# A change to a kernel

A Trainium2 kernel in raw Bass. Each change is traced through the code before it is run; then its result is given, and at the end why.

## The inputs

From the reference program:

~~~python
D_MODEL = 1024
BATCH = 1
SEQ = 1024
DEPTH = 2
A_HEADS = 8
A_HEAD_DIM = 64
A_WIDTH = A_HEADS * A_HEAD_DIM
IDX_HEADS = 8
IDX_DIM = 64
TOPK_MAX = 256
Q_BLOCK = 128
REL_BUCKETS = 32
REL_MAX_DIST = 128
B_HEADS = 4
B_KEY_DIM = 64
B_VAL_DIM = 128
B_KEY_WIDTH = B_HEADS * B_KEY_DIM
B_VAL_WIDTH = B_HEADS * B_VAL_DIM
GATE_RANK = 16
GATE_NORMALIZER = 16.0
GLA_CHUNK = 64
LRU_WIDTH = D_MODEL
LRU_BLOCKS = 4
LRU_BLOCK_DIM = LRU_WIDTH // LRU_BLOCKS
CONV_WIDTH = 4
LRU_C = 8.0
EPS = 1e-6
N_EVEN = (DEPTH + 1) // 2
N_ODD = DEPTH // 2
EVEN_SPLIT_SIZES = (
    A_WIDTH, A_WIDTH, A_WIDTH, A_WIDTH,
    IDX_HEADS * IDX_DIM, IDX_DIM, IDX_HEADS,
    B_KEY_WIDTH, B_KEY_WIDTH, B_VAL_WIDTH,
    B_VAL_WIDTH, GATE_RANK,
)
EVEN_IN = sum(EVEN_SPLIT_SIZES)
MIX_WIDTH_EVEN = A_WIDTH + B_VAL_WIDTH
kernel_name = "hybrid_dsa_gla_rglru_sandwich"
_drawn_inputs = setup_inputs
def setup_inputs(seed: int = 0) -> dict:
    key = jax.random.key(seed)
    ks = jax.random.split(key, 20)
    f32 = jnp.float32
    def nrm(k, shape, scale):
        return jax.random.normal(k, shape, f32) * scale
    u = jax.random.uniform(ks[16], (N_ODD, LRU_WIDTH), f32, 0.9, 0.999)
    a0 = u ** (1.0 / LRU_C)
    return {
        'x': nrm(ks[0], (BATCH, SEQ, D_MODEL), 1.0),
        'rel_bias': nrm(ks[1], (REL_BUCKETS, A_HEADS), 0.2),
        'pre_norm': 1.0 + nrm(ks[2], (DEPTH, D_MODEL), 0.05),
        'post_norm': 1.0 + nrm(ks[3], (DEPTH, D_MODEL), 0.05),
        'even_w_in': nrm(ks[4], (N_EVEN, D_MODEL, EVEN_IN), D_MODEL ** -0.5),
        'even_gate_w2': nrm(ks[5], (N_EVEN, GATE_RANK, B_KEY_WIDTH), GATE_RANK ** -0.5),
        'even_gate_b2': nrm(ks[6], (N_EVEN, B_KEY_WIDTH), 0.1),
        'even_w_out': nrm(ks[7], (N_EVEN, MIX_WIDTH_EVEN, D_MODEL), MIX_WIDTH_EVEN ** -0.5),
        'odd_w_in': nrm(ks[8], (N_ODD, D_MODEL, 2 * LRU_WIDTH), D_MODEL ** -0.5),
        'odd_conv_w': nrm(ks[9], (N_ODD, CONV_WIDTH, LRU_WIDTH), CONV_WIDTH ** -0.5),
        'odd_conv_b': nrm(ks[10], (N_ODD, LRU_WIDTH), 0.02),
        'odd_w_a': nrm(ks[11], (N_ODD, LRU_BLOCKS, LRU_BLOCK_DIM, LRU_BLOCK_DIM), LRU_BLOCK_DIM ** -0.5),
        'odd_b_a': nrm(ks[12], (N_ODD, LRU_WIDTH), 0.02),
        'odd_w_x': nrm(ks[13], (N_ODD, LRU_BLOCKS, LRU_BLOCK_DIM, LRU_BLOCK_DIM), LRU_BLOCK_DIM ** -0.5),
        'odd_b_x': nrm(ks[14], (N_ODD, LRU_WIDTH), 0.02),
        'odd_lambda': jnp.log(a0) - jnp.log1p(-a0),
        'odd_w_out': nrm(ks[15], (N_ODD, LRU_WIDTH, D_MODEL), LRU_WIDTH ** -0.5),
    }
def setup_inputs(seed=0):
    import zlib
    import numpy as np
    out = dict(_drawn_inputs(seed))
    spreads = {}
    factors = {'rel_bias': 3.087, 'odd_b_a': 22.387, 'odd_b_x': 8.0}
    for name, (base, spread) in spreads.items():
        noise = np.random.default_rng([zlib.crc32(name.encode()), seed]).standard_normal(out[name].shape)
        drawn = base * np.exp(spread * noise) if base else spread * noise
        out[name] = __import__('jax').numpy.asarray(drawn.astype(out[name].dtype))
    for name, factor in factors.items():
        out[name] = (out[name] * factor).astype(out[name].dtype)
    return out
~~~

## The kernel

This version passes the check below. Parts that the changes do not touch are left out, as marked.

~~~python
from contextlib import ExitStack, contextmanager
import itertools
from itertools import zip_longest
import numpy as np
import concourse.bass as bass
from concourse import mybir
F32 = mybir.dt.float32
F32R = mybir.dt.float32r
BF16 = mybir.dt.bfloat16
I32 = mybir.dt.int32
ALU = mybir.AluOpType
ACT = mybir.ActivationFunctionType
P = 128
T = 1024
D = 1024
NT = T // P
KD = D // P
HALF = 512
A_HEADS, A_DIM = 8, 64
PAIRS = A_HEADS // 2
TOPK = 256
B_HEADS, B_KEY, B_VAL = 4, 64, 128
CHUNK = 64
NCH = T // CHUNK
RANK = 16
BUCKETS, MAX_DIST = 32, 128
NEAR = 2 * P
# ... lines 28 to 38 left out
BY_COUNT = len(QBS) - len(SIGNED)
# ... lines 40 to 42 left out
def pieces(w):
    return (1, w) if w <= HALF else (2, w // 2)
# ... lines 45 to 60 left out
def build(nc, x, rel_bias, pre_norm, post_norm, even_w_in, even_gate_w2, gate_b2, even_w_out,
# ... lines 62 to 75 left out
    woH = at("woH", [P, KD, D], F32R, R0)
    woL = at("woL", [P, KD, D], F32R, R0 + 32 * KB)
# ... lines 78 to 116 left out
    gst = at("gst", [P, 2, HALF], F32, R1 + 40 * KB)
    g_sig = at("g_sig", [P, HALF], F32, R1 + 46 * KB)
# ... lines 119 to 153 left out
    pT = at("pT", [P, 2, HALF], F32, R1 + 32 * KB)
    near = at("near", [P, 4, NEAR], F32, R1 + 52 * KB)
    mixT = at("mixT", [P, KD, T], F32, R1)
# ... lines 157 to 161 left out
    msH = at("msH", [P, 2, KD, P], F32R, R2 + 16 * KB)
    msL = at("msL", [P, 2, KD, P], F32R, R2 + 32 * KB)
# ... lines 164 to 205 left out
    ps = ctx.enter_context(nc.psum_tensor("ps", [P, 8, HALF], F32))
# ... lines 207 to 214 left out
    C_AV, C_BV, C_BQK, C_AG, C_BG, C_PAIR, C_WOE, C_ODD, C_WOO = 4, 8, 12, 16, 20, 24, 32, 40, 56
# ... lines 216 to 265 left out
    w_hi, w_lo = sem("w_hi"), sem("w_lo")
# ... lines 267 to 285 left out
    s_full, s_masked, max_ready, exp_done = ([sem(f"{n}{e}") for e in range(2)] for n in ("s_full", "s_masked", "max_ready", "exp_done"))
    turn_full, turn_out, pv_done, out_done = sem("turn_full"), sem("turn_out"), sem("pv_done"), sem("out_done")
    rl_ready, rl_full = sem("rl_ready"), sem("rl_full")
    a_gate_in, a_gate_0_in, a_gated = [sem("a_gate_in0"), sem("a_gate_in1")], sem("a_gate_0_in"), sem("a_gated")
    b_gate_in = [sem(f"b_gate_in{j}") for j in range(KD // 2)]
    g_back_in = [sem("g_back_in0"), sem("g_back_in1")]
    b_turned, b_gated = sem("b_turned"), sem("b_gated")
    ms_first = sem("ms_first")
    row_in, units_begun = sem("row_in"), sem("units_begun")
    ms_hi, ms_lo, mix_full, post_rms, post_done, x1_ready = (sem(n) for n in ("ms_hi", "ms_lo", "mix_full", "post_rms", "post_done", "x1_ready"))
# ... lines 296 to 310 left out
    ODD_BANK = [0, 1, 6, 7]
# ... lines 312 to 317 left out
    ATT_BANK, O_BANK = 2, 4
    S_BANK = [2, 4]
    IX_BANK = [2, 4, 6]
    TURN_BANK = [1, 6]
# ... lines 322 to 327 left out
    NW = PAIRS * NT
    BLOCKS, blocks_of = [], []
    for n in range(NW):
# ... lines 331 to 353 left out
    def _(sp):
        def load_raw(c):
            if c >= 2:
                sp.wait_ge(w_lo, c - 1)
# ... lines 358 to 361 left out
            elif c < C_WOE:
                at_col = (AQ, AK)[c % 2] + (c - C_PAIR) // 2 * P
                src = w_even[:, :, at_col:at_col + P]
            elif c < C_ODD or c >= C_WOO:
                k = c - (C_WOE if c < C_ODD else C_WOO)
                w = even_w_out if c < C_ODD else odd_w_out
                sp.dma_start(raw_row[:, c % 2, :], w[0, k * P:(k + 1) * P, :]).then_inc(raw_in[c % 2], 16)
                return
            else:
                n, m = ODD_SEQ[c - C_ODD]
# ... lines 372 to 400 left out
        for i in range(16):
# ... lines 402 to 406 left out
            sp.dma_start(gate_d[c - C_AG, :, hf * HALF:(hf + 1) * HALF], gst[:, hf, :]).then_inc(gate_out[hf], 16)
# ... lines 408 to 418 left out
        def load_a_gate(p, hf):
            if p == 1:
                sp.wait_ge(mask_ready, len(QBS))
            else:
                sp.wait_ge(out_done, (p - 1) * NT + 4 * (hf + 1))
            cols = slice(hf * HALF, (hf + 1) * HALF)
            sp.dma_start(a_gate[:, cols], gate_d[p, :, cols]).then_inc(a_gate_in[hf], 16)
        def load_b_gate(j):
            sp.dma_start(mixT[:, KD // 2 + j, :], gate_d[KD // 2 + j]).then_inc(b_gate_in[j], 16)
# ... lines 428 to 431 left out
        for hf in range(2):
# ... lines 433 to 438 left out
        for hf in range(2):
# ... lines 440 to 446 left out
        load_raw(C_WOE)
        load_raw(C_WOE + 1)
        load_a_gate(3, 0)
        for e in range(2):
            sp.wait_ge(s_full[e], NT * (PAIRS - 1))
# ... lines 452 to 455 left out
        for i in range(2):
            sp.dma_start(g_back[i][:, :, :], gla_d[i * HALF:(i + 1) * HALF, :].rearrange("(t p) n -> p t n", p=P)).then_inc(g_back_in[i], 16)
        load_raw(C_WOE + 2)
        load_b_gate(1)
        load_raw(C_WOE + 3)
# ... lines 461 to 463 left out
        for k in range(4, KD):
            load_raw(C_WOE + k)
        load_raw(C_ODD)
        load_raw(C_ODD + 1)
        sp.wait_ge(out_done, NW)
        sp.dma_start(wpost[:, :], row(post_norm[0])).then_inc(row_in, 16)
        sp.dma_start(wpre1[:, :], row(pre_norm[1])).then_inc(row_in, 16)
        load_raw(C_ODD + 2)
        load_raw(C_ODD + 3)
# ... lines 473 to 489 left out
        for i in range(4, len(ODD_SEQ)):
# ... lines 491 to 493 left out
            load_raw(C_ODD + i)
# ... lines 495 to 511 left out
    def _(pool):
        def low(c):
            pool.wait_ge(w_hi, c + 1)
            if C_WOE <= c < C_ODD:
                k = c - C_WOE
                pool.tensor_tensor(woL[:, k, :], raw_row[:, c % 2, :], woH[:, k, :].bitcast(F32), ALU.subtract).then_inc(w_lo, 1)
            elif c >= C_WOO:
                k = c - C_WOO
                pool.tensor_tensor(w2oL[k][:, :], raw_row[:, c % 2, :], w2oH[k][:, :].bitcast(F32), ALU.subtract).then_inc(w_lo, 1)
            elif c >= C_ODD:
                s = (c - C_ODD) % 3
                pool.tensor_tensor(w_slot_L[s][:, :, :], raw[:, c % 2, :, :], w_slot_H[s][:, :, :].bitcast(F32), ALU.subtract).then_inc(w_lo, 1)
            else:
                s = dst_slot(c)
                pool.tensor_tensor(wL[:, s, :, :], raw[:, c % 2, :, :], wH[:, s, :, :].bitcast(F32), ALU.subtract).then_inc(w_lo, 1)
# ... lines 527 to 530 left out
        def settle_signs():
            j, b = divmod(next(settles), len(SIGNED))
            w, col = (SIGNED[b] + 1) * P, slice(BY_COUNT + b, BY_COUNT + b + 1)
            up_f, up_i, tried_b = bit_up_f[:, b, :], bit_up_i[:, b, :], tried[:, b:b + 1]
            pool.wait_ge(signs_summed[b], j + 1)
            if j == 0:
# ... lines 537 to 541 left out
                pool.tensor_tensor(cand[:, col], up_i[:, 0:1], rej[:, col], ALU.subtract).then_inc(bit_settled[b], 1)
            else:
                own(pool.tensor_scalar(rej[:, col], cnt[:, col], float(w - 2 * TOPK + 1), up_f[:, j - 1:j], ALU.is_gt, ALU.mult))
                pool.tensor_tensor(cand[:, col], tried_b, rej[:, col], ALU.subtract).then_inc(bit_settled[b], 1)
# ... lines 546 to 563 left out
        pool.tensor_tensor(mxL[:, :, :], rawm[:, :, :], mxH[:, :, :].bitcast(F32), ALU.subtract).then_inc(mixed_lo, 1)
# ... lines 565 to 620 left out
        def near_bias(n, e):
# ... lines 622 to 624 left out
            if e:
                pool.wait_ge(s_masked[0], n + 1)
            elif p:
                pool.wait_ge(s_masked[1], n - NT + 1)
# ... lines 629 to 638 left out
        for a in range(NW + 2):
            if a < NW:
                near_bias(a, 1)
            if a + 1 < NW:
# ... lines 643 to 650 left out
            if 25 <= a < 33:
                low(C_WOE + a - 25)
        for t in range(1, NT):
            if t == 2:
                low(C_ODD)
                low(C_ODD + 1)
            pool.wait_ge(ms_hi, t + 1)
            if t >= 2:
                pool.wait_ge(mix_full, t - 1)
            pool.tensor_tensor(msL[:, t % 2, :, :], mixT[:, :, t * P:(t + 1) * P], msH[:, t % 2, :, :].bitcast(F32),
                               ALU.subtract).then_inc(ms_lo, 1)
        def low_gates(n):
            pool.wait_ge(gw_hi, n + 1)
            pool.tensor_tensor(gwL[:, :, :, :], gw_raw[:, :, :, :], gwH[:, :, :, :].bitcast(F32), ALU.subtract).then_inc(gw_lo, 1)
        for i in range(2, len(ODD_SEQ)):
# ... lines 666 to 669 left out
            low(C_ODD + i)
# ... lines 671 to 673 left out
    def _(act):
        def high(c):
            act.wait_ge(raw_in[c % 2], 16 * (c // 2 + 1))
            if C_WOE <= c < C_ODD or c >= C_WOO:
                k = c - (C_WOE if c < C_ODD else C_WOO)
                if c < C_ODD:
                    act.wait_ge(proj_full, len(PRODUCTS))
                    act.activation(woH[:, k, :], raw_row[:, c % 2, :], ACT.Copy).then_inc(w_hi, 1)
                else:
                    act.wait_ge(gate_full, 4 * LRU_BLOCKS)
                    if k >= 2:
                        act.wait_ge(odd_full, len(ODD_HALVES) - (2 if k == 2 else 0))
                    act.activation(w2oH[k][:, :], raw_row[:, c % 2, :], ACT.Copy).then_inc(w_hi, 1)
                return
            if c >= C_ODD:
                i = c - C_ODD
                if i == 2:
                    act.wait_ge(mix_full, NT)
                if i >= 3:
                    act.wait_ge(odd_full, ODD_HALVES.index((i - 3, 1)) + 1)
                act.activation(w_slot_H[i % 3][:, :, :], raw[:, c % 2, :, :], ACT.Copy).then_inc(w_hi, 1)
                return
            if c >= C_AV:
                act.wait_ge(proj_full, last_product(before_in_slot(c)) + 1)
            act.activation(wH[:, dst_slot(c), :, :], raw[:, c % 2, :, :], ACT.Copy).then_inc(w_hi, 1)
# ... lines 699 to 714 left out
        def high_h(t):
            act.wait_ge(h_turned, t + 1)
            b = S_BANK[t % 2]
            act.activation(hH[:, :, t * P:(t + 1) * P], ps[:, b:b + 2, :].rearrange("p b (k n) -> p (b k) n", n=P),
                           ACT.Copy).then_inc(hh_done, 1)
        def high_mixed():
            act.wait_ge(mixed_in, 32)
            act.wait_ge(mixed_pad, 2)
            act.activation(mxH[:, :, :], rawm[:, :, :], ACT.Copy).then_inc(mixed_hi, 1)
        def high_first(q):
            c, hf = FIRST[q]
            cols = slice(hf * HALF, (hf + 1) * HALF)
            act.wait_ge(proj_full, q + 1)
            if c < C_AV:
                act.wait_ge(h_ready, c + 1)
                act.activation(iqH[:, c, cols], ps[:, q % 2, :], ACT.Copy).then_inc(proj_high, 1)
            else:
                act.activation(iwblr[0:A_HEADS, cols], ps[64:64 + A_HEADS, q % 2, :], ACT.Copy)
                act.activation(iwblr[IW_BLR_AT:IW_BLR_AT + RANK, cols], ps[IW_BLR_AT:IW_BLR_AT + RANK, q % 2, :], ACT.Copy)
                act.activation(ikH[0:64, cols], ps[0:64, q % 2, :], ACT.Copy).then_inc(proj_high, 1)
# ... lines 735 to 740 left out
        high(0)
# ... lines 742 to 745 left out
        high(1)
# ... lines 747 to 749 left out
        high(2)
# ... lines 751 to 754 left out
        high(3)
# ... lines 756 to 758 left out
        for q in range(3, 2 * N_IQ):
            high_first(q)
            if q == 3:
                act.wait_ge(bias_sum, 1)
                act.activation(brow[:, :], ps[0:A_HEADS, 7, 0:3 * P], ACT.Copy).then_inc(bias_row, 1)
                act.wait_ge(bias_row, 1)
                act.dma_start(bias_d, brow[:, :].unsqueeze(1).to_broadcast([A_HEADS, P, 3 * P])).then_inc(bias_out, 16)
            if q == 6:
                high(4)
            if q == 7:
                high(5)
# ... lines 770 to 779 left out
        def values_out(name, s, t):
# ... lines 781 to 783 left out
            act.activation(dst[:, t, s * NEAR:(s + 1) * NEAR], ps[:, q % 2, 0:NEAR], ACT.Copy).then_inc(proj_copied, 1)
        sums = itertools.count()
        def sum_signs():
            s = next(sums)
            j, b = divmod(s, len(SIGNED))
            qb, col = SIGNED[b], slice(BY_COUNT + b, BY_COUNT + b + 1)
# ... lines 790 to 800 left out
        for i, (name, a, b) in enumerate(INDEXED):
# ... lines 802 to 805 left out
            if i in (7, 11):
                high(C_AV + 2 + (i == 11))
        for c in (8, 9):
            high(c)
# ... lines 810 to 813 left out
        for c in (10, 11):
            high(c)
# ... lines 816 to 819 left out
        for c in (12, 13):
            high(c)
        for pr, g_l in ((0, g_a), (1, kdec[:, 1, :])):
            for hf in range(2):
                act.wait_ge(proj_full, nth_product("gate", pr, hf) + 1)
                act.activation(g_l[:, hf * HALF:(hf + 1) * HALF], ps[:, GATE_BANK(pr, hf), :], ACT.Identity,
# ... lines 826 to 851 left out
        for n, i in enumerate(BQK_ORDER):
            for hf in range(2):
                q = nth_product("bqk", i, hf)
                act.wait_ge(proj_full, q + 1)
                act.activation(bqk[:, i, hf * HALF:(hf + 1) * HALF], ps[:, q % 2, :], ACT.Copy).then_inc(proj_copied, 1)
                for m in range(SIGNS_KEYS[2 * n + hf]):
                    sum_signs()
            high(C_BQK + 2 + n)
            if n % 2 == 0:
                exponents(n // 2)
        def keys_out(t):
# ... lines 863 to 865 left out
            act.activation(kn[:, t % 2, :, :], ps[:, O_BANK, NEAR:2 * NEAR].rearrange("p (a n) -> p a n", a=2), ACT.Copy).then_inc(kn_ready, 1)
        def gla_result(u):
# ... lines 868 to 872 left out
            act.activation(g_st[:, u % 2, :].rearrange("p (j e n) -> p e j n", j=2, e=2),
                           ps[:, O_BANK:O_BANK + 2, 0:NEAR].rearrange("p e (j n) -> p e j n", j=2), ACT.Copy)
            for h in range(B_HEADS):
                ins = act.activation(gjunk[:, h, :], ps[:, O_BANK + h % 2, h // 2 * B_VAL:(h // 2 + 1) * B_VAL], ACT.Square,
                                     accum_out=gssq[:, u * B_HEADS + h:u * B_HEADS + h + 1])
            ins.then_inc(o_out, 1)
        for i in range(16):
            c, hf = C_AG + i // 2, i % 2
            q = nth_product("g", c, hf)
            act.wait_ge(proj_full, q + 1)
            if c > C_AG:
                act.wait_ge(gate_out[hf], 16 * (c - C_AG))
            act.activation(gst[:, hf, :], ps[:, q % 2, :], ACT.Copy)
            if i:
                act.wait_ge(silu_done, i)
            else:
                act.wait_ge(decs_ready, 2)
            act.activation(g_sig[:, :], ps[:, q % 2, :], ACT.Sigmoid).then_inc(proj_copied, 1)
            if hf:
                high(c + 2)
            for t in range(NT):
                if i == gla_at(t)[0]:
                    keys_out(t)
            for t in range(NT):
                if i == gla_at(t)[2]:
                    gla_result(t)
            for m in range(SIGNS_GATES[i]):
                sum_signs()
        act.wait_ge(o_out, NT)
        act.activation(grms, gssq, ACT.Sqrt, bias=epst, scale=1.0 / B_VAL).then_inc(gla_root, 1)
        def split_pair(p, f):
            hf, j = divmod(f, 2)
            act.wait_ge(proj_full, nth_product("pair", p, f) + 1)
            if p == 1:
                act.wait_ge(mask_ready, len(QBS))
            if p >= 2:
                for e in range(2):
                    act.wait_ge(s_full[e], NT * (p - 1))
            act.activation(qkH[p % 2][:, j, hf * HALF:(hf + 1) * HALF], ps[:, PAIR_BANK(p, f), :], ACT.Copy,
                           scale=LOGIT_SCALE[j]).then_inc(proj_high, 1)
        def exponent(n, e):
            i, c, w = buffer_of(n, e), column_of(n, e), (n % NT + 1) * P
            act.wait_ge(max_ready[e], n + 1)
            act.activation(prob[:, i, 0:w], prob[:, i, 0:w], ACT.Exp, bias=nmx[:, c:c + 1],
                           accum_out=lsum[:, c:c + 1]).then_inc(exp_done[e], 1)
        def copy_turned(g, e):
            m = BLOCKS[g][2]
            act.wait_ge(turn_full, 2 * g + e + 1)
            if g == 0:
                for t in range(2):
                    act.wait_ge(gla_out[t], 8 * NT)
# ... lines 924 to 940 stand in the diff
                for j in range(2):
                    if a == ended[p - 1, 2 + j] + 1:
                        high(C_PAIR + 2 * p + j)
            if a == 30:
                act.wait_ge(par_in, 16)
# ... lines 946 to 962 stand in the diff
        for t in range(NT + 1):
            if t < NT:
                b = S_BANK[t % 2]
                act.wait_ge(mix_full, t + 1)
                own(act.activation(junk2[:, :].rearrange("p (b w) -> p b w", b=2), ps[:, b:b + 2, :], ACT.Square, accum_out=ssq[:, t:t + 1]))
                root(t, ssq, post_rms)
                if t + 2 < NT:
                    split_mix(t + 2)
                act.wait_ge(x1_ready, t + 1)
                square(t, xt1[:, t % 2, :], ssq, junk2)
                root(t, ssq, rms1_ready)
            if t:
                u = t - 1
                act.wait_ge(h1_turned, u + 1)
                act.activation(h1H[:, :, u * P:(u + 1) * P], ps[:, 6:8, :].rearrange("p b (k n) -> p (b k) n", n=P),
                               ACT.Copy).then_inc(h1h_done, 1)
        act.wait_ge(xr_pad, 1)
        def xr_of(n, j, hf):
            i = odd_half(n, j, hf)
            act.wait_ge(odd_full, i + 1)
            if n and hf == 0:
                act.wait_ge(conv_done, 2 * (n - 1) + j + 1)
            act.activation(xr[:, j, 3 + hf * HALF:3 + (hf + 1) * HALF], ps[:, ODD_BANK[i % 4], :], ACT.Copy).then_inc(xr_ready, 1)
        def xch_of(n, j):
            if n:
                act.wait_ge(gate_full, 4 * n)
            act.wait_ge(conv_done, 2 * n + j + 1)
            act.activation(xcH[:, j, :], xc[:, j, :], ACT.Copy).then_inc(xch_done, 1)
        def gate_weights(n):
            act.wait_ge(gw_in, 32 * n + 32)
            if n:
                act.wait_ge(gate_full, 4 * n)
            act.activation(gwH[:, :, :, :], gw_raw[:, :, :, :], ACT.Copy).then_inc(gw_hi, 1)
        def silu_of(n, j):
            if n:
                act.wait_ge(y_done, 2 * (n - 1) + j + 1)
            for hf in range(2):
                i = odd_half(n, 2 + j, hf)
                act.wait_ge(odd_full, i + 1)
                act.activation(silu_g[:, j, hf * HALF:(hf + 1) * HALF], ps[:, ODD_BANK[i % 4], :], ACT.Sigmoid).then_inc(sgg_done, 1)
        def sigmoids(n):
            for j in range(2):
                if n:
                    act.wait_ge(recurred, 2 * (n - 1) + j + 1)
                for g, dst, bias in ((0, t_r, bias_a), (1, t_i, bias_x)):
                    act.wait_ge(gate_full, 4 * n + 2 * j + g + 1)
                    b = S_BANK[g]
                    act.activation(dst[:, j, :].rearrange("p (b w) -> p b w", b=2), ps[:, b:b + 2, :], ACT.Sigmoid,
# ... lines 1011 to 1021 left out
        def split_y(k):
# ... lines 1023 to 1027 left out
            act.activation(ysH[k][:, :], y[:, k, :], ACT.Copy).then_inc(ys_hi, 1)
        act.wait_ge(lam_3, 1)
        high(C_ODD + 2)
# ... lines 1031 to 1033 left out
        for j in range(2):
            xr_of(0, j, 1)
            high(C_ODD + 3 + j)
        for j in range(2):
            xch_of(0, j)
        for n in range(LRU_BLOCKS):
            if n + 1 < LRU_BLOCKS:
                for j in range(2):
                    for hf in range(2):
                        xr_of(n + 1, j, hf)
                    high(C_ODD + ODD_SEQ.index((n + 1, j)) + 3)
# ... lines 1045 to 1048 left out
            if n + 1 < LRU_BLOCKS:
                silu_of(n, 0)
                high(C_ODD + ODD_SEQ.index((n, 2)) + 3)
# ... lines 1052 to 1055 left out
                if n + 2 < LRU_BLOCKS:
                    high(C_ODD + ODD_SEQ.index((n, 3)) + 3)
        n = LRU_BLOCKS - 1
        for k in range(2):
            high(C_WOO + k)
# ... lines 1061 to 1065 left out
        high(C_WOO + 2)
# ... lines 1067 to 1069 left out
        high(C_WOO + 3)
        high(C_WOO + 4)
        split_y(6)
        high(C_WOO + 5)
        split_y(7)
        for k in range(6, KD):
            high(C_WOO + k)
# ... lines 1077 to 1082 left out
    def _(dve):
# ... lines 1084 to 1094 left out
        def low_h(t):
            dve.wait_ge(hh_done, t + 1)
            b = S_BANK[t % 2]
            toks = slice(t * P, (t + 1) * P)
            dve.tensor_tensor(hL[:, :, toks], ps[:, b:b + 2, :].rearrange("p b (k n) -> p (b k) n", n=P),
                              hH[:, :, toks].bitcast(F32), ALU.subtract).then_inc(hl_done, 1)
        def low_first(q):
            c, hf = FIRST[q]
            cols = slice(hf * HALF, (hf + 1) * HALF)
            dve.wait_ge(proj_high, q + 1)
            if c < C_AV:
                dve.wait_ge(h_ready, c + 5)
                dve.tensor_tensor(iqL[:, c, cols], ps[:, q % 2, :], iqH[:, c, cols].bitcast(F32), ALU.subtract).then_inc(proj_free, 1)
            else:
                dve.tensor_tensor(ikL[0:64, cols], ps[0:64, q % 2, :], ikH[0:64, cols].bitcast(F32), ALU.subtract).then_inc(proj_free, 1)
# ... lines 1110 to 1144 left out
        def settle(i):
            cols = slice(0, BY_COUNT)
            dve.wait_ge(dve_step, steps.n)
            own(dve.tensor_scalar(rej[:, cols], cnt[:, cols], float(TOPK), float(1 << (BITS - 1 - i)), ALU.is_lt, ALU.mult))
            if i < BITS - 1:
                own(dve.scalar_tensor_tensor(cand[:, cols], cand[:, cols], 1 << (BITS - 2 - i), rej[:, cols],
                                             ALU.bitwise_xor, ALU.bitwise_xor))
            else:
                own(dve.tensor_tensor(cand[:, cols], cand[:, cols], rej[:, cols], ALU.bitwise_xor))
        def gates_summed(pr):
            dve.wait_ge(ln_ready, pr + 1)
            g_l, g_n = ((g_a, g_n0), (kdec[:, 1, :], g_n1))[pr]
            own(dve.scalar_tensor_tensor(g_l[:, :], g_l[:, :], 0.0, g_n[:, :], ALU.min, ALU.subtract))
# ... lines 1158 to 1160 left out
            last = gc[:, :, CHUNK - 1:CHUNK].to_broadcast([P, NCH, CHUNK])
            dve.tensor_tensor(g_d[:, :].rearrange("p (c n) -> p c n", n=CHUNK), gc, last, ALU.subtract).then_inc(cum_ready, 1)
# ... lines 1163 to 1202 left out
        counted = slice(0, BY_COUNT)
# ... lines 1204 to 1221 left out
        def settle_ties(b):
            qb, col = SIGNED[b], slice(BY_COUNT + b, BY_COUNT + b + 1)
# ... lines 1224 to 1260 left out
        def low_pair_result(p, f):
            hf, j = divmod(f, 2)
            cols = slice(hf * HALF, (hf + 1) * HALF)
            dve.wait_ge(proj_high, 2 * N_IQ + 4 * p + f + 1)
            dve.scalar_tensor_tensor(qkL[p % 2][:, j, cols], ps[:, PAIR_BANK(p, f), :], LOGIT_SCALE[j], qkH[p % 2][:, j, cols].bitcast(F32),
                                     ALU.mult, ALU.subtract).then_inc(proj_free, 1)
        def masked(n, e):
# ... lines 1268 to 1270 left out
            b = S_BANK[e]
            dve.wait_ge(s_full[e], n + 1)
# ... lines 1273 to 1275 left out
            dve.tensor_tensor_reduce(out=prob[:, i, 0:w].rearrange("p (b w) -> p b w", b=banks),
# ... lines 1277 to 1279 left out
                                     accum_out=mx[:, c:c + 1]).then_inc(s_masked[e], 1)
            dve.wait_ge(s_masked[e], n + 1)
# ... lines 1282 to 1288 left out
        def attended(n):
# ... lines 1290 to 1292 left out
            toks = slice(qb * P, (qb + 1) * P)
            if p:
                dve.wait_ge(a_gate_in[qb // 4], 16 * p)
                own(dve.tensor_tensor(rl_wide[:, :], ps[:, 7, P:2 * P], a_gate[:, toks], ALU.mult))
            else:
                own(dve.tensor_copy(rl_wide[:, :], ps[:, 7, P:2 * P]))
            dve.tensor_tensor(mixT[:, p, toks], ps[:, 7, 0:P], rl_wide[:, :], ALU.mult).then_inc(out_done, 1)
        def gate_first_pair():
            dve.wait_ge(a_gate_0_in, 16)
            dve.wait_ge(out_done, NT)
            dve.tensor_tensor(mixT[:, 0, :], mixT[:, 0, :], a_gate_0[:, :], ALU.mult).then_inc(a_gated, 1)
        def gate_b(i):
            j, hf = B_PIECES[i]
            cols = slice(hf * HALF, (hf + 1) * HALF)
            dve.wait_ge(b_gate_in[j], 16)
            dve.wait_ge(b_turned, i + 1)
            dve.tensor_tensor(mixT[:, KD // 2 + j, cols], ps[:, 0, :], mixT[:, KD // 2 + j, cols], ALU.mult).then_inc(b_gated, 1)
        gla_mask(3)
        make_mask(2)
        make_mask(3)
        gla_state(3)
        make_mask(4)
        gla_mask(4)
        make_mask(5)
        gla_state(4)
        for t in (5, 6):
            gla_mask(t)
            gla_state(t)
        gla_mask(7)
        settle_ties(1)
        gla_state(7)
        make_mask(6)
        for f in range(2):
            low_pair_result(0, f)
        for a in range(NW + 3):
            if a == 0:
                for hf in range(2):
                    dve.wait_ge(gate_out[hf], 16 * KD)
            if a == 2 * NT + 2:
                dve.wait_ge(a_gated, 1)
            if 0 <= a - 2 < NW:
                attended(a - 2)
            if pieces_at(a - 1)[1] is not None:
                gate_b(pieces_at(a - 1)[1])
            for p, f in ended:
                if ended[p, f] == a - 1:
                    low_pair_result(p, f)
            if 0 <= a - 1 < NW:
                inverses(a - 1)
            if a < NW:
                masked(a, 0)
# ... lines 1344 to 1349 stand in the diff
            if a == NT + 4:
                gate_first_pair()
# ... lines 1352 to 1359 stand in the diff
            own(dve.reciprocal(rstd[:, t:t + 1], rms[:, t:t + 1]))
            if wait_out is not None:
                wait_out()
            dve.scalar_tensor_tensor(tmp[:, t % 2, :].rearrange("p (b w) -> p b w", b=2), ps[:, b:b + 2, :], rstd[:, t:t + 1],
                                     weight[:, :].rearrange("p (b w) -> p b w", b=2), ALU.mult, ALU.mult).then_inc(posts, 1)
            dve.wait_ge(posts, t + 1)
            dve.wait_ge(x_in_sems[t % 2], 16 * (t // 2 + 1))
            dst = xt if wait_out is None else tmp
            dve.tensor_tensor(dst[:, t % 2, :], xt[:, t % 2, :], tmp[:, t % 2, :], ALU.add).then_inc(xs, 1)
        for t in range(NT + 1):
            if t < NT:
                after(t, S_BANK[t % 2], wpost, post_rms, xt1, tmp1, x1_in, post_done, x1_ready)
                dve.wait_ge(rms1_ready, t + 1)
                own(dve.reciprocal(rstd[:, t:t + 1], rms[:, t:t + 1]))
                if t >= 2:
                    dve.wait_ge(h1_turned, t - 1)
                dve.scalar_tensor_tensor(hn1[:, t % 2, :], xt1[:, t % 2, :], rstd[:, t:t + 1], wpre1[:, :],
                                         ALU.mult, ALU.mult).then_inc(h1_ready, 1)
            if t:
                u = t - 1
                dve.wait_ge(h1h_done, u + 1)
                toks = slice(u * P, (u + 1) * P)
                for i in range(2):
                    ins = dve.tensor_tensor(h1L[i][:, :, toks], ps[:, 6 + i, :].rearrange("p (k n) -> p k n", n=P),
                                            h1H[:, 4 * i:4 * i + 4, toks].bitcast(F32), ALU.subtract)
                ins.then_inc(h1l_done, 1)
            if t == 4:
                odd_decay()
        dve.wait_ge(mix_full, NT)
        dve.memset(xr[:, :, 0:3], 0.0).then_inc(xr_pad, 1)
        def convolve(n, j):
            J = 2 * n + j
            if n:
                dve.wait_ge(input_gated, 2 * (n - 1) + j + 1)
            dve.wait_ge(xr_pad, 1)
            dve.wait_ge(xr_ready, evictions(odd_half(n, j, 1))[0])
            own(dve.tensor_scalar(xc[:, j, :], xr[:, j, 0:T], conv_w[:, J:J + 1, 0], conv_b[:, J:J + 1], ALU.mult, ALU.add))
            for i in range(1, 4):
                ins = dve.scalar_tensor_tensor(xc[:, j, :], xr[:, j, i:i + T], conv_w[:, J:J + 1, i], xc[:, j, :], ALU.mult, ALU.add)
                if i < 3:
                    own(ins)
                else:
                    ins.then_inc(conv_done, 1)
        def low_conv(n, j):
            dve.wait_ge(xch_done, 2 * n + j + 1)
            dve.tensor_tensor(xcL[:, j, :], xc[:, j, :], xcH[:, j, :].bitcast(F32), ALU.subtract).then_inc(xcl_done, 1)
        def gate_input(n, j):
            dve.wait_ge(gate_sig, 4 * n + 2 * j + 2)
            dve.tensor_tensor(t_i[:, j, :], t_i[:, j, :], xc[:, j, :], ALU.mult).then_inc(input_gated, 1)
# ... lines 1409 to 1412 left out
        def silu_half(n, j, hf):
            i = odd_half(n, 2 + j, hf)
            cols = slice(hf * HALF, (hf + 1) * HALF)
            dve.wait_ge(sgg_done, evictions(i)[1])
            dve.tensor_tensor(silu_g[:, j, cols], ps[:, ODD_BANK[i % 4], :], silu_g[:, j, cols], ALU.mult).then_inc(silu_g_done, 1)
# ... lines 1418 to 1426 left out
        def low_y(k):
            dve.wait_ge(ys_hi, k + 1)
            dve.tensor_tensor(ysL[k][:, :], y[:, k, :], ysH[k][:, :].bitcast(F32), ALU.subtract).then_inc(ys_lo, 1)
# ... lines 1430 to 1457 left out
        for hf in range(2):
# ... lines 1459 to 1461 left out
        for hf in range(2):
# ... lines 1463 to 1475 left out
    def _(pe):
# ... lines 1477 to 1480 left out
        def three(dst, lhs, rhs, k, nk):
            (lH, lL), (rH, rL) = lhs, rhs
            pe.matmul(dst, lH, rH, start=k == 0, stop=False)
            pe.matmul(dst, lH, rL, start=False, stop=False)
            return pe.matmul(dst, lL, rH, start=False, stop=k == nk - 1)
        def weights_first(bank, weights, hf, xs=(lambda k: hH[:, k, :], lambda k: hL[:, k, :]), ks=range(KD)):
            cols = slice(hf * HALF, (hf + 1) * HALF)
            for k in ks:
                last = three(ps[:, bank, :], [w[:, k, :] for w in weights], [h(k)[:, cols] for h in xs], k, KD)
            return last
# ... lines 1491 to 1498 left out
        def column_half(c, q, hf):
            s = dst_slot(c)
            pe.wait_ge(w_lo, c + 1)
            bank_free(q)
            weights_first(q % 2, (wH[:, s], wL[:, s]), hf).then_inc(proj_full, 1)
        def token_tile(name, i, t, ks=range(KD)):
            c = {"av": C_AV, "bv": C_BV}[name] + 2 * i
            slot, q = dst_slot(c), nth_product(name, i, t)
            if ks[0] == 0:
                pe.wait_ge(w_lo, c + 2)
                bank_free(q)
            toks = slice(t * P, (t + 1) * P)
            for k in ks:
                last = three(ps[:, q % 2, 0:NEAR], (hH[:, k, toks], hL[:, k, toks]),
                             (wH[:, slot:slot + 2, k, :], wL[:, slot:slot + 2, k, :]), k, KD)
            if ks[-1] == KD - 1:
                last.then_inc(proj_full, 1)
# ... lines 1516 to 1518 left out
        def turn_h(t, src, first_bank, full):
            for k in range(KD):
                last = pe.transpose(ps[:, first_bank + k // 4, k % 4 * P:(k % 4 + 1) * P], src[:, t % 2, k * P:(k + 1) * P], ident[:, :])
            last.then_inc(full, 1)
        def turn_x(t):
# ... lines 1524 to 1526 left out
            turn_h(t, hn0, S_BANK[t % 2], h_turned)
        def first_chunk(q):
            c, hf = FIRST[q]
            if c < C_AV:
                pe.wait_ge(w_lo, c + 1)
# ... lines 1532 to 1545 left out
        for t in range(NT):
            last = pe.matmul(ps[:, nth_product("iw") % 2, t * A_HEADS:(t + 1) * A_HEADS], iwblr[0:A_HEADS, t * P:(t + 1) * P],
                             ident[0:A_HEADS, 0:A_HEADS], start=True, stop=True)
        last.then_inc(proj_full, 1)
        pe.wait_ge(ik_twice, 32)
        pe.wait_ge(bias_row, 1)
        def head_product(e, b, w, q, k):
            rows = slice(64 * e, 64 * e + 64)
            (qh, ql), (kh, kl) = [t[rows] for t in q], [t[rows] for t in k]
            banks, wb = pieces(w)
            for i in range(banks):
                cols = slice(i * wb, (i + 1) * wb)
                yield pe.matmul(ps[:, b + i, 0:wb], qh, kh[:, cols], start=True, stop=False)
                yield pe.matmul(ps[:, b + i, 0:wb], qh, kl[:, cols], start=False, stop=False)
                yield pe.matmul(ps[:, b + i, 0:wb], ql, kh[:, cols], start=False, stop=True)
        def side_by_side(products):
            last = [None, None]
            for pair in zip_longest(*products):
                for e, ins in enumerate(pair):
                    if ins is not None:
                        last[e] = ins
            return last
        def head_scores(qb, c):
            toks = slice(qb * P, (qb + 1) * P)
# ... lines 1570 to 1584 left out
        rank_rows = slice(IW_BLR_AT, IW_BLR_AT + RANK)
        pe.wait_ge(w2_in, 64)
        for pr in range(2):
            for hf in range(2):
                pe.matmul(ps[:, GATE_BANK(pr, hf), :], w2[rank_rows, pr, :], iwblr[rank_rows, hf * HALF:(hf + 1) * HALF],
# ... lines 1590 to 1595 left out
        def gla_turn(t):
            toks = slice(t * P, (t + 1) * P)
# ... lines 1598 to 1606 left out
            for pr in range(2):
                last = pe.transpose(ps[:, O_BANK, NEAR + pr * P:NEAR + (pr + 1) * P], bqk[:, 2 + pr, toks], ident[:, :])
            last.then_inc(kn_full, 1)
# ... lines 1610 to 1627 left out
        def gla_output(u):
# ... lines 1629 to 1633 left out
            for pr in range(2):
                cols = slice(pr * B_VAL, (pr + 1) * B_VAL)
                for cc in range(2):
                    c = 2 * u + cc
                    for e in range(2):
                        pe.matmul(ps[cc * CHUNK:(cc + 1) * CHUNK, O_BANK + e, cols],
                                  bqk[64 * e:64 * e + 64, pr, c * CHUNK:(c + 1) * CHUNK],
                                  state[64 * e:64 * e + 64, c % 4, pr, :], start=True, stop=False)
                for e in range(2):
                    h = 2 * pr + e
                    last = pe.matmul(ps[:, O_BANK + e, cols], att[:, u % 2, h, :], bv[:, u, h * B_VAL:(h + 1) * B_VAL],
                                     start=False, stop=True)
            last.then_inc(o_full, 1)
# ... lines 1647 to 1653 left out
        def pair_part(p, f, part):
            hf, j = divmod(f, 2)
            if part == 0:
                pe.wait_ge(w_lo, C_PAIR + 2 * p + j + 1)
# ... lines 1658 to 1663 left out
            last = weights_first(PAIR_BANK(p, f), (wH[:, j], wL[:, j]), hf, ks=range(2 * part, 2 * part + 2))
            if part == 3:
                last.then_inc(proj_full, 1)
        def head_logits(n):
            p, qb = divmod(n, NT)
            toks = slice(qb * P, (qb + 1) * P)
            h, l = qkH[p % 2], qkL[p % 2]
            pe.wait_ge(proj_free, low_count("pair", p, 1 if qb < NT // 2 else 3))
            if n:
                for e in range(2):
                    pe.wait_ge(s_masked[e], n)
            both = side_by_side([head_product(e, S_BANK[e], keys(qb), (h[:, 0, toks], l[:, 0, toks]), (h[:, 1, :], l[:, 1, :]))
                                 for e in range(2)])
            for e, ins in enumerate(both):
                ins.then_inc(s_full[e], 1)
        def turn(g):
            n, first, m = BLOCKS[g]
            for e in range(2):
                if first == 0:
                    pe.wait_ge(exp_done[e], n + 1)
                if g:
                    pe.wait_ge(turn_out, 2 * (g - 1) + e + 1)
                for i in range(m):
                    last = pe.transpose(ps[:, TURN_BANK[e], i * P:(i + 1) * P],
                                        prob[:, buffer_of(n, e), (first + i) * P:(first + i + 1) * P], ident[:, :])
                last.then_inc(turn_full, 1)
        def spread_inverse(n):
            pe.wait_ge(rl_ready, n + 1)
            if n:
                pe.wait_ge(out_done, n)
            pe.transpose(ps[:, 7, P:2 * P], rl[:, n % 2, :, :], ident[:, :]).then_inc(rl_full, 1)
        def weigh(g):
            n, first, m = BLOCKS[g]
            p, qb = divmod(n, NT)
            pe.wait_ge(turn_out, 2 * g + 2)
            for i in range(m):
                kb = first + i
                both = [pe.matmul(ps[e * A_DIM:(e + 1) * A_DIM, 7, 0:P], v[:, kb, (2 * p + e) * A_DIM:(2 * p + e + 1) * A_DIM],
                                  pT[:, e, i * P:(i + 1) * P], start=kb == 0, stop=kb == qb) for e in range(2)]
            for ins in both:
                ins.then_inc(pv_done, 1)
        def turn_gla(i):
            j, hf = B_PIECES[i]
            pe.wait_ge(gla_scaled, 4 * hf + 4)
            if i:
                pe.wait_ge(b_gated, i)
            else:
                pe.wait_ge(proj_free, low_count("pair", PAIRS - 1, 3))
# ... lines 1712 to 1717 stand in the diff
        pe.wait_ge(o_out, NT)
        for a in range(NW + 2):
            parts = filler(a)
# ... lines 1721 to 1726 stand in the diff
                    pair_part(*parts.pop(0))
                if i == 0:
                    if pieces_at(a)[0] is not None:
                        turn_gla(pieces_at(a)[0])
                    spread_inverse(a - 1)
                weigh(g)
            for part in parts:
                pair_part(*part)
# ... lines 1735 to 1753 stand in the diff
                pe.wait_ge(h1l_done, t)
# ... lines 1755 to 1762 stand in the diff
            for s in range(2):
                out_tile(2 * i + s + 2, s, *even, post_done, mix_full)
                turn_h1(2 * i + s + 1, 1 - s)
        def odd_chunk(i, ks=range(KD)):
            c, hf = ODD_HALVES[i]
            if hf == 0 and ks[0] == 0:
                pe.wait_ge(w_lo, C_ODD + c + 1)
            if i >= 4:
                conv, gates = evictions(i - 4)
                if ODD_SEQ[ODD_HALVES[i - 4][0]][1] < 2:
                    pe.wait_ge(xr_ready, conv)
                else:
                    pe.wait_ge(silu_g_done, gates)
            last = weights_first(ODD_BANK[i % 4], (w_slot_H[c % 3], w_slot_L[c % 3]), hf,
                                 xs=(lambda k: h1H[:, k, :], lambda k: h1L[k // 4][:, k % 4, :]), ks=ks)
            if ks[-1] == KD - 1:
                last.then_inc(odd_full, 1)
        def block_gates(n):
            pe.wait_ge(xcl_done, 2 * n + 2)
            pe.wait_ge(gw_lo, n + 1)
            for j in range(2):
                for g in range(2):
                    if 4 * n + 2 * j >= 2:
                        pe.wait_ge(gate_sig, 4 * n + 2 * j + g - 1)
                    for hf in range(2):
                        cols = slice(hf * HALF, (hf + 1) * HALF)
                        for k in range(2):
                            last = three(ps[:, S_BANK[g] + hf, :],
                                         (gwH[:, g, k, j * P:(j + 1) * P], gwL[:, g, k, j * P:(j + 1) * P]),
                                         (xcH[:, k, cols], xcL[:, k, cols]), k, 2)
                    last.then_inc(gate_full, 1)
        odd_chunk(0)
        odd_chunk(1, range(KD // 2))
        turn_h1(NT - 1, 1)
        odd_chunk(1, range(KD // 2, KD))
        pe.wait_ge(post_done, NT)
        pe.wait_ge(h1h_done, NT)
        pe.wait_ge(h1l_done, NT)
        for i in range(2, 8):
            odd_chunk(i)
        for n in range(LRU_BLOCKS):
            block_gates(n)
            first = odd_half(n, 2, 0)
            for i in range(first, first + (8 if n + 2 < LRU_BLOCKS else 4)):
                odd_chunk(i)
        def final_part(t, k):
            toks = slice(t * P, (t + 1) * P)
            for hf in range(2):
                cols = slice(hf * HALF, (hf + 1) * HALF)
                last = three(ps[:, W2_BANK[t % 4] + hf, :], (ysH[k][:, toks], ysL[k][:, toks]), (w2oH[k][:, cols], w2oL[k][:, cols]), k, KD)
            return last
        pe.wait_ge(gate_sig, 4 * LRU_BLOCKS)
        for k in range(KD):
            pe.wait_ge(w_lo, C_WOO + k + 1)
            pe.wait_ge(ys_lo, k + 1)
            for t in range(4):
# ... lines 1819 to 1823 left out
                if (k, t) != (0, 3):
                    last = final_part(t, k)
                if k == KD - 1:
                    last.then_inc(mix2_full, 1)
        for t in range(4, NT):
            pe.wait_ge(post2_done, t - 3)
            for k in range(KD):
                last = final_part(t, k)
            last.then_inc(mix2_full, 1)
# ... lines 1833 to 1871 left out
~~~

## The check

Each version is built for the chip and then run in the instruction-level simulator with its race detector on. The run must end, and the outputs must be finite and agree with the reference within bounds. A version can fail by a data race, a semaphore race, a deadlock, NaN or inf, wrong values, a read of memory that it has not written, or a refusal by the build. The simulator fills memory that was never written with NaN and refuses most reads of bytes that still belong to an earlier tile. The race detector takes semaphore waits and drains, with what follows from them, as order. Queue order serves between TensorE's matmuls and transposes, except in the row-tile case below; on another engine it does not order a compute instruction's write after an earlier compute instruction's read, whatever the distance. It also counts as data races, when nothing orders them, two engines on one PSUM bank and 32-partition quadrant, reads included; two matmuls from different row tiles of one tiling mode into one bank and quadrant; and two Pool instructions in which different Q7 cores both read or both write the same 16 partitions, the cores being counted from each operand's start partition. A wait on an engine's compute instruction covers its earlier compute instructions. Most reads of SBUF or PSUM bytes last written under another tensor's name are refused, padding included.

## Change 1, to the kernel above

~~~diff
--- before.py
+++ after.py
@@ -924,17 +924,31 @@
             else:
                 act.wait_ge(pv_done, 2 * g)
             act.activation(pT[:, e, 0:m * P], ps[:, TURN_BANK[e], 0:m * P], ACT.Copy).then_inc(turn_out, 1)
+        def split_mix(t):
+            if t < 2:
+                act.wait_ge(a_gated, 1)
+                act.wait_ge(out_done, NW - NT + t + 1)
+                act.wait_ge(b_gated, KD // 2)
+                for e in range(2):
+                    act.wait_ge(s_full[e], NW)
+            else:
+                act.wait_ge(mix_full, t - 1)
+            act.activation(msH[:, t % 2, :, :], mixT[:, :, t * P:(t + 1) * P], ACT.Copy).then_inc(ms_hi, 1)
         for f in range(2):
             split_pair(0, f)
         for a in range(NW + 2):
             for p, f in ended:
                 if ended[p, f] == a - 1:
                     split_pair(p, f)
+            if 25 <= a < 33:
+                high(C_WOE + a - 25)
             groups = blocks_of[a - 1] if 1 <= a <= NW else []
             for i in range(2):
                 for g in groups[i:i + 1]:
                     for e in range(2):
                         copy_turned(g, e)
+                if a == NW - 1:
+                    split_mix(i)
                 if a < NW:
                     exponent(a, i)
             for p in range(1, PAIRS):
@@ -946,17 +960,9 @@
                 act.wait_ge(gla_scaled, NT)
                 own(act.activation(lam_e, lam, ACT.Abs))
                 act.activation(lam_e, lam_e, ACT.Exp, scale=-1.0).then_inc(lam_1, 1)
-            if 25 <= a < 33:
-                high(C_WOE + a - 25)
         act.wait_ge(a_gated, 1)
         act.wait_ge(out_done, NW)
         act.wait_ge(b_gated, len(B_PIECES))
-        def split_mix(t):
-            if t >= 2:
-                act.wait_ge(mix_full, t - 1)
-            act.activation(msH[:, t % 2, :, :], mixT[:, :, t * P:(t + 1) * P], ACT.Copy).then_inc(ms_hi, 1)
-        split_mix(0)
-        split_mix(1)
         act.wait_ge(b_turned, len(B_PIECES))
         high(C_ODD)
         high(C_ODD + 1)
@@ -1344,6 +1350,9 @@
                 if pieces_at(a)[0] is not None:
                     gate_b(pieces_at(a)[0])
                 masked(a, 1)
+            if a == NW - 1:
+                dve.wait_ge(ms_hi, 1)
+                dve.tensor_tensor(msL[:, 0, :, :], mixT[:, :, 0:P], msH[:, 0, :, :].bitcast(F32), ALU.subtract).then_inc(ms_first, 1)
             if a == 0:
                 dve.wait_ge(gla_root, 1)
                 dve.reciprocal(grstd, grms).then_inc(gla_norm, 1)
@@ -1352,8 +1361,6 @@
             if a == 0:
                 settle_ties(0)
                 make_mask(7)
-        dve.wait_ge(ms_hi, 1)
-        dve.tensor_tensor(msL[:, 0, :, :], mixT[:, :, 0:P], msH[:, 0, :, :].bitcast(F32), ALU.subtract).then_inc(ms_first, 1)
         dve.wait_ge(row_in, 32)
         def after(t, b, weight, full_rms, xt, tmp, x_in_sems, posts, xs, wait_out=None):
             dve.wait_ge(full_rms, t + 1)
@@ -1712,6 +1719,21 @@
             for t in range(NT // 2):
                 last = pe.transpose(ps[:, 0, t * P:(t + 1) * P], g_back[hf][:, t, j * P:(j + 1) * P], ident[:, :])
             last.then_inc(b_turned, 1)
+        def out_tile(t, s, mh, ml, woh, wol, lo_done, freed, full):
+            if isinstance(t, int) and t == 0:
+                pe.wait_ge(ms_first, 1)
+            else:
+                pe.wait_ge(lo_done, t)
+            if freed is not None:
+                pe.wait_ge(freed, t - 1)
+            for hf in range(2):
+                cols = slice(hf * HALF, (hf + 1) * HALF)
+                for k in range(KD):
+                    if isinstance(t, int) and t == 0 and hf == 0:
+                        pe.wait_ge(w_lo, C_WOE + k + 1)
+                    last = three(ps[:, S_BANK[s] + hf, :], (mh[:, s, k, :], ml[:, s, k, :]), (woh[:, k, cols], wol[:, k, cols]), k, KD)
+            last.then_inc(full, 1)
+        even = (msH, msL, woH, woL, ms_lo)
         for f in range(2):
             for part in range(4):
                 pair_part(0, f, part)
@@ -1721,6 +1743,9 @@
             groups = blocks_of[a - 1] if 1 <= a <= NW else []
             if a < NW:
                 head_logits(a)
+            if a == NW:
+                pe.wait_ge(s_masked[0], NW)
+                out_tile(0, 0, *even, None, mix_full)
             for i, g in enumerate(groups):
                 turn(g)
                 if parts:
@@ -1735,19 +1760,6 @@
             if pieces_at(a)[1] is not None:
                 turn_gla(pieces_at(a)[1])
         pe.wait_ge(out_done, NW)
-        pe.wait_ge(w_lo, C_ODD)
-        def out_tile(t, s, mh, ml, woh, wol, lo_done, freed, full):
-            if isinstance(t, int) and t == 0:
-                pe.wait_ge(ms_first, 1)
-            else:
-                pe.wait_ge(lo_done, t)
-            if freed is not None:
-                pe.wait_ge(freed, t - 1)
-            for hf in range(2):
-                cols = slice(hf * HALF, (hf + 1) * HALF)
-                for k in range(KD):
-                    last = three(ps[:, S_BANK[s] + hf, :], (mh[:, s, k, :], ml[:, s, k, :]), (woh[:, k, cols], wol[:, k, cols]), k, KD)
-            last.then_inc(full, 1)
         def turn_h1(t, s):
             pe.wait_ge(h1_ready, t + 1)
             if not (isinstance(t, int) and t == 0):
@@ -1755,8 +1767,6 @@
             for k in range(KD):
                 last = pe.transpose(ps[:, 6 + k // 4, k % 4 * P:(k % 4 + 1) * P], hn1[:, s, k * P:(k + 1) * P], ident[:, :])
             last.then_inc(h1_turned, 1)
-        even = (msH, msL, woH, woL, ms_lo)
-        out_tile(0, 0, *even, None, mix_full)
         out_tile(1, 1, *even, None, mix_full)
         turn_h1(0, 0)
         with rounds(pe, (NT - 2) // 2) as i:
~~~

### Trace

1. Hunks in order.
 - ACT, definition: `split_mix` moves ahead of the attention loop. For t < 2 it waits `a_gated` 1, `out_done` NW-NT+t+1, `b_gated` KD//2 and both `s_full` NW. It reads `mixT` and writes `msH` slot t%2.
 - ACT, loop: `high(C_WOE + a - 25)` moves from the end of a trip to its start (`raw_row`, `woH`, `w_hi`). `split_mix(i)` runs at a = 31. The calls after the loop go.
 - DVE: the subtraction for tile 0 (`msL` slot 0, `ms_first`) moves to trip a = 31, after `masked(a, 1)`.
 - PE: `out_tile` is defined earlier and gains waits on `w_lo` per k. `out_tile(0, 0, ...)` runs at a = 32, before `turn` (banks 2 and 3, `mix_full`). `pe.wait_ge(w_lo, C_ODD)` goes.

2. Constants: NT = 8, PAIRS = 4, NW = 32, KD = 8, C_WOE = 32, C_ODD = 40. `split_mix(0)` needs `out_done` 25 and `split_mix(1)` needs 26. Window n = 24 is p = 3, qb = 0 and n = 25 is qb = 1, so these counts mark the last A pair written for tokens 0-127 and 128-255. Pairs 1 and 2 are earlier windows. Pair 0 is covered by `a_gated`, which follows the in-place multiply of `mixT[:, 0, :]`.

3. Are rows 4-7 of `mixT` complete for both tiles? `gate_b` writes `cols` of half hf for row KD//2+j. Tiles 0 and 1 lie in half 0, which has four pieces. `b_gated` 4 covers them if `B_PIECES` puts all of half 0 first. That list is left out, so its order is not established here. No printed line contradicts it.

4. Can later mixed writes touch what ACT reads? `attended(26..31)` writes `mixT[:, 3, toks]` with toks from 256 up. Half-1 pieces write columns 512 up. Both are disjoint from columns 0-255, given the order in step 3.

5. Deadlock question for ACT at a = 31. `s_full` 32 comes from `head_logits(31)`, first on PE in trip 31, which waits `s_masked[e]` 31 from DVE trip 30. `out_done` 25 and 26 come from DVE trips 26 and 27. The first group copy before `split_mix(0)` needs `turn_full`, which needs `exp_done` 31 from ACT trip 30. For the second group, `pv_done` comes from `weigh`, after `spread_inverse(30)`. That needs `rl_ready` 31 (`inverses(30)`, before the new DVE wait) and `out_done` 30 (`attended(29)`, first in DVE trip 31). No edge leads to DVE after its new wait.

6. DVE at a = 31: `masked(31, 0)` and `masked(31, 1)` need `s_full` 32 and the near bias. Then `dve.wait_ge(ms_hi, 1)` needs only ACT's `split_mix(0)`. Could ACT need something DVE does later? `gate_b(pieces_at(31)[0])` sits before the wait; `pieces_at` is left out, but the fourth piece would have to come after trip 31 to block. The eight pieces must finish within trips ending at 34, and two positions per trip exist up to trip 31. Nothing printed shows so late a fourth piece. The subtraction's read of `mixT` on the same engine follows its writes through `out_done`, `b_gated`, ACT and `ms_hi`, which is a real completion order.

7. PE at a = 32: `ms_first` comes from DVE trip 31. `w_lo` runs from 33 to 40 over k. The 40th is `low(39)` in Pool trip 32, after `w_hi` 40 from ACT `high(39)`. In the new place `high(39)` is at the start of ACT trip 32, before `copy_turned` of window 31. This matters: PE has not issued `turn` for window 31, so the old place at the end would have closed a cycle. Before it, ACT needs `max_ready` 32 for `exponent(31, e)`, produced around `masked(31, e)`, ahead of the DVE wait.

8. Raw row for `high(39)`: `load_raw(39)` waits `w_lo` 38, that is `low(37)` in Pool trip 30. SP's `out_done` NW wait follows all these loads, so SP does not close a cycle. Pool trip 31 needs `s_masked[0]` 32, present. Pool lines 643-650 are left out. If they serve window 31's inverse, that needs `exp_done` 32 and DVE trip 32, whose first work is `attended(30)` from PE trip 31, so it still closes.

9. First trip of the moved `high`, a = 25: `high(32)` waits `proj_full` for all products, now before the copies of window 24. PE trip 25 can stall in `weigh` without those copies, so the last pair product must be issued by trip 24 or with trip 25's first group. `filler` and `ended` are left out. Pair 3 has its f = 1 half due at window 24 and f = 3 at window 28, so a late finish would be a hang. The `turn_gla` pieces wait for the last low half and need up to eight places afterwards, which favours an early finish. Undecided but plausible.

10. PSUM banks: `out_tile(0, 0)` writes banks 2 and 3. Their last reader is `masked(31, 0)`, and `pe.wait_ge(s_masked[0], NW)` orders it. Window traffic still pending uses banks 1, 6, 7, and 0 for `turn_gla`. `masked(31, 1)` uses banks 4 and 5. `out_tile(1, 1)` writes banks 4 and 5 after `out_done` NW, which DVE posts after `masked(31, 1)`. Each half starts with k = 0 `start=True` in its own bank, and nothing else accumulates there. The Trainium skill's PSUM page asks for a guard by bank and quadrant between engines; these waits supply it.

11. SBUF reuse: `msH` is 8 KiB at R2+16 KiB and `msL` 8 KiB at R2+32 KiB. The other tenants are declared in left-out lines. The `s_full` NW waits retire every read of the query and key splits before either write. Whether `prob`, `g_back[1]` or `v` shares those ranges cannot be seen; the old order after `out_done` 32 and all eight pieces would have hidden that. Pool's write of `msL` slot 1 now rests on `ms_hi` 2 and its own position after the loop, with the same open question.

12. Removed waits: `w_lo` C_ODD equals C_WOE+7+1 = 40, reached at k = 7 of half 0, so half 1 and later tiles are covered. ACT keeps `a_gated`, `out_done` NW and all pieces after the loop, so `split_mix(2)` and later are protected, with `mix_full` 1 for slot 0. An early `mix_full` 1 releases only ACT's tile loop and `split_mix(2)`, both behind those waits, and Pool's t = 2, which also needs `ms_hi` 3.

13. Operand legality: the same instructions as before, on ACT, DVE and PE, with unchanged shapes. `msH`, `msL` and `even` are defined before use in PE program order. `split_mix` is a closure called after its definition.

14. Weighing: no printed line gives a race or a cycle. The riskiest new access is the write of `msH`/`msL` during attention, closed on visible tenants by `act.wait_ge(s_full[e], NW)`. The early bank 2/3 write is closed by `s_masked[0]` NW. Residual doubt lies in the hidden layout, `B_PIECES` order and `ended`. The forecast is a pass.

Verdict before the run: it passes the check (chance of passing: 75 in 100).

### Result

The version passed the check. It also gave the right result on a Trainium2 chip.

## Why change 1 passed

A near version deadlocked:

~~~text
DeadlockException: Deadlock detected!
simulate(): machine quiescent with 44 timeline(s) still parked — deadlock:
  core 0 I-1401: parked on SemWait { wait: SyncWait { sync_type: semaphore, id: 115, ant_name: Some("w_hi"), wait_mode: sem_ge_imm, wait_value: Some(40), wait_reg: None }, receive_overhead_ns: 35 }
  core 0 I-2768: parked on SemWait { wait: SyncWait { sync_type: semaphore, id: 180, ant_name: Some("turn_full"), wait_mode: sem_ge_imm, wait_value: Some(93), wait_reg: None }, receive_overhead_ns: 4 }
[cut]
~~~

From that version to this one:

~~~diff
--- before.py
+++ after.py
@@ -941,4 +941,6 @@
                 if ended[p, f] == a - 1:
                     split_pair(p, f)
+            if 25 <= a < 33:
+                high(C_WOE + a - 25)
             groups = blocks_of[a - 1] if 1 <= a <= NW else []
             for i in range(2):
@@ -959,6 +961,4 @@
                 own(act.activation(lam_e, lam, ACT.Abs))
                 act.activation(lam_e, lam_e, ACT.Exp, scale=-1.0).then_inc(lam_1, 1)
-            if 25 <= a < 33:
-                high(C_WOE + a - 25)
         act.wait_ge(a_gated, 1)
         act.wait_ge(out_done, NW)
~~~

The riskiest place is PE trip `a == NW`. There `out_tile(0, 0, *even, None, mix_full)` now runs before `turn(g)` and waits `pe.wait_ge(w_lo, C_WOE + k + 1)`, up to 40 at k = 7. The fortieth `w_lo` comes from Pool's `low(39)` in its trip 32, which first waits `w_hi` 40. That count comes from ACT's `high(39)`, also in trip 32.

This version puts `if 25 <= a < 33:` / `high(C_WOE + a - 25)` ahead of the group copies, so `w_hi` 40 needs nothing from window 31's turns.

The near version ran it after them. ACT sat in `copy_turned` of window 31 for a `turn_full` that PE would issue only after `out_tile`. That gives the cycle PE on `w_lo`, Pool on `w_hi`, ACT on `turn_full`, PE again. The message shows `w_hi` at 40 and `turn_full` at 93, which is 2·46 + 0 + 1. It does not name engines: I-1401 is likely Pool's `low(39)` and I-2768 likely ACT's first copy for window 31. PE's own park is not among the printed lines; it follows from the code.

The deciding rule is from the code: each engine's waits block its later instructions, so no wait may depend on work queued behind it.

Tile 0's other early accesses rest on `s_masked[0]` at NW for banks 2 and 3, and on `s_full`, `a_gated`, `out_done` and `b_gated` for the SBUF side.

The trace in hindsight. The forecast was right. Step 7 decided it: it saw that the old place of `high(39)` "would have closed a cycle", which is the near version's deadlock. The counts 25 and 26 for `out_done`, 33 to 40 for `w_lo` and 38 for `load_raw(39)` recount correctly.

Steps 3, 6, 8, 9 and 11 rested partly on left-out lines: `B_PIECES`, `pieces_at`, Pool's loop body, `ended` and `filler`, and the SBUF layout. The pass settles in the checker that the moved `high(32)` does not stall trip 25, that the fourth B piece comes soon enough, and that the early `msH` and `msL` writes race with nothing. For the chip, the right result was reported separately.

To carry over. When work that needs the last of a chain of split weights moves ahead of an engine's turns, follow each new wait through Pool and ACT, and check that the ACT step feeding it is queued before any ACT wait on those turns.
